# A change to a kernel

A Trainium2 kernel in raw Bass. Each change is traced through the code before it is run; then its result is given, and at the end why.

## The inputs

From the reference program:

~~~python
D_MODEL = 1024
BATCH = 1
SEQ = 512
DEPTH = 1
N_META = 16
CHUNK = 128
ROPE_BASE = 10000.0
EPS = 1e-6
MLA_HEADS = 8
MLA_Q_LORA = 384
MLA_KV_LORA = 256
MLA_NOPE = 64
MLA_ROPE = 32
MLA_V = 64
MLA_QK = MLA_NOPE + MLA_ROPE
RET_HEADS = 8
RET_DK = 64
RET_DV = 128
PEER_HEADS = 8
PEER_NKEYS = 128
PEER_EXPERTS = PEER_NKEYS * PEER_NKEYS
PEER_DQ = 128
PEER_TOPK = 16
PEER_BLOCK = 256
IN_SIZES = (MLA_Q_LORA, MLA_KV_LORA, MLA_ROPE, RET_HEADS * RET_DK, RET_HEADS * RET_DK,
            RET_HEADS * RET_DV, RET_HEADS * RET_DV, D_MODEL, D_MODEL)
IN_WIDTH = sum(IN_SIZES)
GLA_HEADS = 4
GLA_DK = 64
GLA_DV = 128
GLA_GATE_RANK = 16
GLA_GATE_TAU = 16.0
GLA_CHUNK = 64
GLA_QK = GLA_HEADS * GLA_DK
GLA_V = GLA_HEADS * GLA_DV
ATTN_HEADS = 8
ATTN_HEAD_DIM = 64
ATTN_DIM = ATTN_HEADS * ATTN_HEAD_DIM
DILATED_PAIRS = ((128, 1), (512, 4), (2048, 16))
ATTN_BLOCK = 128
MIX_WIDTH = GLA_V + ATTN_DIM
IN_WIDTH_2 = sum(IN_SPLITS)
D_FF = 2816
CONV_WIDTH = 3
N_MOD = 6
def setup_inputs(seed=0):
    out = dict(first_inputs(seed))
    for name, value in second_inputs(seed + 1).items():
        if name != "x":
            out[name + "_2"] = value
    return out
def setup_inputs(seed=0):
    import zlib
    import numpy as np
    out = dict(_drawn_inputs(seed))
    spreads = {}
    factors = {'g_q_lora': 7.537,
     'g_kv_lora': 6.575,
     'g_qk_q': 7.953,
     'g_qk_k': 7.256,
     'g_ret_gn': 3.468,
     'norm1_g_2': 8.0,
     'gla_b_gate_2': 8.0,
     'gla_norm_g_2': 8.0,
     'q_norm_g_2': 8.0,
     'k_norm_g_2': 8.0,
     'norm2_g_2': 8.0,
     'conv_b_2': 8.0}
    for name, (base, spread) in spreads.items():
        noise = np.random.default_rng([zlib.crc32(name.encode()), seed]).standard_normal(out[name].shape)
        drawn = base * np.exp(spread * noise) if base else spread * noise
        out[name] = __import__('jax').numpy.asarray(drawn.astype(out[name].dtype))
    for name, factor in factors.items():
        out[name] = (out[name] * factor).astype(out[name].dtype)
    return out
~~~

## The kernel

This version passes the check below. Parts that the changes do not touch are left out, as marked.

~~~python
from contextlib import ExitStack
import numpy as np
import concourse.bass as bass
from concourse import mybir
from concourse.alu_op_type import AluOpType as ALU
ACT = mybir.ActivationFunctionType
AX = mybir.AxisListType
F32 = mybir.dt.float32
F32R = mybir.dt.float32r
U32 = mybir.dt.uint32
P = 128
D = 1024
KD = D // P
SEQ = 512
NT = SEQ // P
META = 16
KEYS = SEQ + META
# ... lines 18 to 25 left out
GLA_H, GLA_DK, GLA_DV, GLA_CHUNK, GLA_RANK, GLA_TAU = 4, 64, 128, 64, 16, 16.0
DIL_H, DIL_E = 8, 64
DFF = 2816
NF = DFF // P
def shape_constants():
# ... lines 31 to 50 left out
    col = np.arange(KEYS)[None, :]
# ... lines 52 to 64 left out
    keep = np.ones((P, SEQ), np.float32)
# ... lines 66 to 86 left out
    def tensor(self, program):
        program(self.nc.tensor)
    def vector(self, program):
        program(self.nc.vector)
    def scalar(self, program):
        program(self.nc.scalar)
    def sync(self, program):
        program(self.nc.sync)
    def gpsimd(self, program):
        program(self.nc.gpsimd)
# ... lines 97 to 134 left out
class Tables:
    def __init__(self, ph, **tables):
        self.tiles = {name: ph.sb(name, shape) for name, (shape, _) in tables.items()}
        self.loads = [(self.tiles[name][:], src) for name, (_, src) in tables.items()]
    def __getitem__(self, name):
        return self.tiles[name]
# ... lines 141 to 146 left out
class Side:
    BANKS = 2
    def __init__(self, gather, first, count, units):
        self.gather, self.first, self.count, self.units = gather, first, count, units
    def steps(self, u):
        if not 0 <= u < self.units:
            return range(0)
        return range(self.first + self.count * u // self.units, self.first + self.count * (u + 1) // self.units)
    def vector(self, dve, u):
        for s in self.steps(u):
            self.gather.vector(dve, s)
    def scalar(self, act, u):
        for s in self.steps(u):
            self.gather.scalar(act, s)
    def tensor(self, pe, u):
        for s in self.steps(u):
            self.gather.tensor(pe, s)
    def gpsimd(self, pool, u):
        u = min(max(u, 0), self.units - 1)
        self.gather.fetch_to(pool, self.steps(u).start)
class Alone:
    BANKS = 0
    def vector(self, dve, u):
        pass
    def scalar(self, act, u):
        pass
    def tensor(self, pe, u):
        pass
    def gpsimd(self, pool, u):
        pass
ALONE = Alone()
def norm_transpose(nc, name, consts, resid, hs, gain_dram, meta=None, mod=None, load=None, tokens=range(NT), early=(), keep=None, side=ALONE):
    ident, half = consts["ident"], consts["half"]
    with Phase(nc, name) as ph:
# ... lines 181 to 187 left out
        xn = ph.sb("xn", [P, 2, D]) if keep is None else keep
        slots = 2 if keep is None else NT
        whole = ph.sb("whole", [P, 2, KD, P])
# ... lines 191 to 193 left out
            ph.sem(n) for n in ("early_landed", "gained", "sums", "means", "roots", "scaled", "turned"))
        act_out, dve_out, hi_made, lo_made, lo_dve, ready, dve_link = (
# ... lines 196 to 201 stand in the diff
            sp.dma_start(gain[:], gain_dram).then_inc(gained, 16)
            if load is not None:
                x_dram, meta_dram = load
                for t in range(NT):
                    sp.dma_start(resid[:, t, :], x_dram[t * P:(t + 1) * P, :]).then_inc(loaded[t], 16)
# ... lines 207 to 209 left out
        def _(act):
            for i, (t, rows, col) in enumerate(tiles):
# ... lines 212 to 216 left out
            for i, (t, rows, col) in enumerate(tiles):
                act.wait_ge(turned, 2 * i + 1)
                if i >= 2:
                    act.wait_ge(lo_made, i - 1)
                    act.wait_ge(lo_dve, i - 1)
                for k in range(4):
                    ins = act.activation(whole[:, i % 2, k, 0:rows], tp[:, (2 * i) % 4, k * P:k * P + rows], ACT.Identity,
# ... lines 224 to 227 left out
                act.activation(hs[:, 0, :, col:col + rows], whole[:, i % 2, :, 0:rows], ACT.Copy).then_inc(hi_made, 1)
                side.scalar(act, i)
        @block.gpsimd
        def _(pool):
            def split(i):
                t, rows, col = tiles[i]
                pool.wait_ge(hi_made, i + 1)
                pool.tensor_tensor(hs[:, 1, 0:4, col:col + rows], whole[:, i % 2, 0:4, 0:rows],
                                   hs[:, 0, 0:4, col:col + rows].bitcast(F32), ALU.subtract).then_inc(lo_made, 1)
# ... lines 237 to 246 stand in the diff
            link = Link(dve, dve_link)
            dve.wait_ge(gained, 16)
# ... lines 249 to 256 left out
            n = len(tiles)
            for i in range(n + 2):
                if i < n:
                    t, rows, col = tiles[i]
# ... lines 261 to 263 left out
                    if i >= 2 and keep is None:
                        dve.wait_ge(turned, 2 * (i - 1))
                    dve.tensor_scalar(xn[0:rows, i % slots, :], src(t, rows), rstd[0:rows, t:t + 1], None, ALU.mult).then_inc(scaled, 1)
                if 1 <= i <= n:
                    t, rows, col = tiles[i - 1]
                    dve.wait_ge(turned, 2 * i)
                    if i >= 3:
                        dve.wait_ge(lo_made, i - 2)
                        dve.wait_ge(lo_dve, i - 2)
                    for k in range(4):
                        ins = dve.tensor_scalar(whole[:, (i - 1) % 2, 4 + k, 0:rows], tp[:, (2 * i - 1) % 4, k * P:k * P + rows],
                                                fac[:, 4 + k:5 + k], shift[:, 4 + k:5 + k], ALU.mult, ALU.add)
                    ins.then_inc(dve_out, 1)
# ... lines 277 to 287 stand in the diff
                pe.wait_ge(scaled, i + 1)
                if i >= 2:
# ... lines 290 to 293 left out
                if i >= 2:
                    pe.wait_ge(dve_out, i - 1)
                for k in range(4, 8):
                    ins = pe.transpose(tp[:, (2 * i + 1) % 4, (k - 4) * P:(k - 4) * P + rows], xn[0:rows, i % slots, k * P:(k + 1) * P], ident[0:rows, 0:rows])
                ins.then_inc(turned, 1)
                side.tensor(pe, i)
class HeadNorm:
    FIRST, STEP = 2 * KD + 5, 3
    TURN, TAKE = 2, 8
    BANKS = 2
    def sync(self, sp, u):
# ... lines 305 to 307 left out
    def __init__(self, ph, consts, aq, ak, gains, qT, kT, n, side):
        H = DIL_H
        self.ident, self.side = consts["ident"], side
# ... lines 311 to 317 left out
    def item(self, u, after=0):
        j, rest = divmod(u - after - self.FIRST, self.STEP)
        return j if rest == 0 and 0 <= j < len(self.items) else None
    def scalar(self, act, u, T):
        j = self.item(u)
        if j is not None:
            src, c, t = self.items[j]
            if j >= 1:
                act.wait_ge(self.summed, j)
            act.activation(self.sq[:], src[:, t, :], ACT.Square).then_inc(self.squared, 1)
        j = self.item(u, self.TAKE)
        if j is not None:
            src, c, t = self.items[j]
            act.wait_ge(self.turned, j + 1)
            act.activation(self.dst[c][:, :, t * P:(t + 1) * P], T[:, j % 2, :].rearrange("p (c q) -> p c q", q=P), ACT.Copy,
                           scale=self.gains[c][:, 0:1]).then_inc(self.copied, 1)
    def vector(self, dve, u):
        j = self.item(u)
        if j is not None:
            dve.wait_ge(self.squared, j + 1)
            dve.tensor_reduce(self.ss8[:, j, :], self.sq[:].rearrange("p (h e) -> p h e", e=DIL_E), AX.X, ALU.add).then_inc(self.summed, 1)
            dve.wait_ge(self.summed, j + 1)
            dve.tensor_scalar(self.ms8[:, j, :], self.ss8[:, j, :], 1.0 / DIL_E, EPS, ALU.mult, ALU.add).then_inc(self.means, 1)
        j = self.item(u, self.TURN - 1)
        if j is not None:
            src, c, t = self.items[j]
            x = src[:, t, :].rearrange("p (h e) -> p h e", e=DIL_E)
            dve.wait_ge(self.roots, j + 1)
            dve.tensor_tensor(x, x, bc(self.rstd8[:, j, :], 2, DIL_E), ALU.mult).then_inc(self.normed, 1)
    def gpsimd(self, pool):
        for j in range(len(self.items)):
            self.side.gpsimd(pool, self.FIRST + self.STEP * j + self.TURN - 1)
            pool.wait_ge(self.means, j + 1)
            pool.tensor_tensor(self.rstd8[:, j, :], self.ms8[:, j, :], self.half[:, 0:DIL_H], ALU.pow).then_inc(self.roots, 1)
    def tensor(self, pe, u, T):
        j = self.item(u, self.TURN)
        if j is not None:
            src, c, t = self.items[j]
            pe.wait_ge(self.normed, j + 1)
            if j >= 2:
                pe.wait_ge(self.copied, j - 1)
            for k in range(4):
                ins = pe.transpose(T[:, j % 2, k * P:(k + 1) * P], src[:, t, k * P:(k + 1) * P], self.ident[:])
            ins.then_inc(self.turned, 1)
class Modulation:
    BANKS, SLOTS, EVERY = 0, 2, 5
    def __init__(self, ph, space, b_ada, mod, w_ada):
        self.ada = [space[:, 2 * r:2 * r + 2, :].rearrange("p a n -> p (a n)") for r in range(self.SLOTS)]
        self.cond, self.junk = (space[:, a:a + 2, :].rearrange("p a n -> p (a n)") for a in (4, 6))
        self.b_ada, self.mod, self.w_ada = b_ada, mod, w_ada
        self.rows = 6 * KD
# ... lines 369 to 384 left out
    def scalar(self, act, u, T):
        if u == 0:
            act.activation(self.cond, self.cond, ACT.Silu).then_inc(self.active, 1)
    def finish(self, act):
        act.wait_ge(self.summed, self.rows)
    def vector(self, dve, u):
        for j in self.rows_at(u):
            if j == 0:
                dve.wait_ge(self.active, 1)
            dve.wait_ge(self.landed[j % self.SLOTS], 16 * (j // self.SLOTS + 1))
            if j >= 1:
                dve.wait_ge(self.summed, j)
            dve.tensor_tensor_reduce(self.junk, self.ada[j % self.SLOTS], self.cond, 1.0, 0.0, ALU.mult, ALU.add, self.mod[:, j:j + 1]).then_inc(self.summed, 1)
            if j == self.rows - 1:
                dve.wait_ge(self.summed, self.rows)
                dve.tensor_tensor(self.mod[:], self.mod[:], self.b_ada[:], ALU.add)
    def gpsimd(self, pool):
        pass
    def tensor(self, pe, u, T):
        pass
# ... lines 405 to 407 left out
def project(nc, name, hs, jobs, ring, early=(), guest=None, yields=None, tokens=SEQ, side=ALONE):
    CUT = 4
    AHEAD = 0 if side.BANKS else 3
    with Phase(nc, name) as ph:
        raw = ring.raw
        RAW = raw.shape[1]
        cut = ph.sb("cut", [P, CUT, 2, BANK], F32R)
        NB = 8 - guest.BANKS - side.BANKS
        acc = ph.ps("acc", [P, NB + guest.BANKS, BANK])
        T = acc[:, NB:, :]
        landed = [ph.sem(f"landed{i}") for i in range(RAW)]
        early_landed, hi_made, lo_made, used, done, tok_out, feat_out = (
            ph.sem(n) for n in ("early_landed", "hi_made", "lo_made", "used", "done", "tok_out", "feat_out"))
        units = [(i, k) for i in range(len(jobs)) for k in range(KD)]
# ... lines 422 to 432 left out
        def freed(u):
            i, k = units[u]
# ... lines 435 to 437 left out
        def _(sp):
            for u, (i, k) in enumerate(units):
                if u < RAW:
                    continue
                sp.wait_ge(lo_made, u - RAW + 1)
# ... lines 443 to 450 left out
        def _(pe):
            for u, (i, k) in enumerate(units):
# ... lines 453 to 455 left out
                pe.wait_ge(lo_made, u + 1)
                for j, dst in enumerate(outs[i]):
# ... lines 458 to 461 left out
                    if out[0] == "tok":
                        rows, col, _ = dst
                        bank = acc[0:rows, o % NB, 0:n]
                        pe.matmul(bank, hs[:, 0, k, col:col + rows], hi[:, 0:n], start=first, stop=False)
                        pe.matmul(bank, hs[:, 0, k, col:col + rows], lo[:, 0:n], start=False, stop=False)
                        ins = pe.matmul(bank, hs[:, 1, k, col:col + rows], hi[:, 0:n], start=False, stop=last)
                    else:
                        c = slice(j * P, min((j + 1) * P, n))
                        bank = acc[0:c.stop - c.start, o % NB, 0:tokens]
                        pe.matmul(bank, hi[:, c], hs[:, 0, k, 0:tokens], start=first, stop=False)
                        pe.matmul(bank, hi[:, c], hs[:, 1, k, 0:tokens], start=False, stop=False)
                        ins = pe.matmul(bank, lo[:, c], hs[:, 0, k, 0:tokens], start=False, stop=last)
# ... lines 474 to 480 left out
        def _(dve):
# ... lines 482 to 488 left out
            for u, (i, k) in enumerate(units):
                n = jobs[i][0].shape[1]
                dve.wait_ge(hi_made, u + 1)
                dve.tensor_tensor(cut[:, u % CUT, 1, 0:n], raw[:, u % RAW, 0:n], cut[:, u % CUT, 0, 0:n].bitcast(F32),
                                  ALU.subtract).then_inc(lo_made, 1)
# ... lines 494 to 499 left out
        def _(act):
# ... lines 501 to 509 left out
            for u, (i, k) in enumerate(units):
# ... lines 511 to 523 left out
def out_project(nc, name, actT, w_dram, kchunks, resid, ring, gate=None, out_dram=None, tiles=range(NT), side=ALONE):
    R = 2
    n = len(tiles)
    NO = 2 * n
    TOK = n * P
    with Phase(nc, name) as ph:
        raw = ring.raw
        wcut = ph.sb("wcut", [P, R, 2, D], F32R)
        acut = ph.sb("acut", [P, R, 2, TOK], F32R)
        tmp = ph.sb("tmp", [P, 2, BANK])
        acc = ph.ps("acc", [P, NO, BANK])
# ... lines 535 to 540 stand in the diff
            for c in range(R, kchunks):
                sp.wait_ge(lo_made, c - R + 1)
                sp.dma_start(raw[:, c % R, :], w_dram[c * P:(c + 1) * P, :]).then_inc(landed[c % R], 16)
            if out_dram is not None:
                for i, t in enumerate(tiles):
                    sp.wait_ge(added, 2 * (i + 1))
                    sp.dma_start(out_dram[t * P:(t + 1) * P, :], resid[:, t, :]).then_inc(stored, 16)
                sp.wait_ge(stored, 16 * n)
        @block.scalar
        def _(act):
            for c in range(kchunks):
                if c >= R:
                    act.wait_ge(landed[c % R], 16 * (c // R))
# ... lines 554 to 560 stand in the diff
                i, h = divmod(o, 2)
                rows, cols = slice(i * P, (i + 1) * P), slice(h * BANK, (h + 1) * BANK)
# ... lines 563 to 565 left out
                return pe.matmul(acc[:, o, :], acut[:, r, 1, rows], wcut[:, r, 0, cols], start=False, stop=(c == kchunks - 1))
            for c in range(kchunks - R):
# ... lines 568 to 581 stand in the diff
        @block.vector
        def _(dve):
            for c in range(kchunks):
                r = c % R
# ... lines 586 to 592 stand in the diff
                dve.wait_ge(done, o + 1)
                if gate is None:
                    dve.tensor_tensor(dst, acc[:, o, :], dst, ALU.add).then_inc(added, 1)
                else:
                    dve.tensor_tensor(tmp[:, o % 2, :], acc[:, o, :], gate[:, h * BANK:(h + 1) * BANK], ALU.mult).then_inc(gated, 1)
                    dve.wait_ge(gated, o + 1)
                    dve.tensor_tensor(dst, tmp[:, o % 2, :], dst, ALU.add).then_inc(added, 1)
def attention(nc, name, consts, qT, kT, v, vmeta, table, meta, scale, oT, early, tiles=range(NT), side=ALONE, fetch=True):
    ident = consts["ident"]
    t0, NG = tiles[0], len(tiles)
    NJ = tiles[-1] + 1
# ... lines 604 to 608 left out
    with Phase(nc, name) as ph:
# ... lines 610 to 623 left out
        units = [(h, n) for h in range(H) for n in tiles]
# ... lines 625 to 631 left out
        def _(pe):
            def score(u):
                h, n = units[u]
# ... lines 635 to 643 left out
            def turn(u):
                h, n = units[u]
# ... lines 646 to 670 left out
            n_u = len(units)
            for u in range(n_u + 4):
                if u < n_u:
                    score(u)
                if 2 <= u <= n_u + 1:
# ... lines 676 to 682 stand in the diff
                h, n = units[u]
                L = meta + (n + 1) * P
# ... lines 685 to 692 left out
            def norm(u):
                h, n = units[u]
# ... lines 695 to 703 left out
            n_u = len(units)
            for u in range(n_u + 6):
                if u < n_u:
                    bias(u)
                if 1 <= u <= n_u:
# ... lines 709 to 715 stand in the diff
                h, n = units[u]
                L = meta + (n + 1) * P
# ... lines 718 to 724 left out
            def copy(u):
                h, n = units[u]
# ... lines 727 to 731 left out
                if meta and n == tiles[-1]:
                    act.wait_ge(turned_m, u + 1)
                    act.activation(probTm[0:meta, h % 2, :], M[0:meta, :], ACT.Copy).then_inc(copied_m, 1)
            n_u = len(units)
            for u in range(n_u + 2):
                if u < n_u:
# ... lines 738 to 744 stand in the diff
    with Phase(nc, "ret") as ph:
        decay = ph.sb("decay", [P, H, SEQ])
# ... lines 747 to 767 left out
        jobs = [(rq, t, P, qT, t * P) for t in range(NT)] + [(rk, t, P, kT, t * P) for t in range(NT)] + [(rk, NT, META, kT, SEQ)]
# ... lines 769 to 789 left out
        def _(dve):
# ... lines 791 to 809 left out
            def norm(h):
# ... lines 811 to 821 left out
                for n in range(NT):
                    ins = dve.tensor_scalar(yn[:, h % 2, n, :], Y[:, h % 2, n * P:(n + 1) * P], mv[:, h, n, 0:1], rstd[:, h, n:n + 1], ALU.subtract, ALU.mult)
                ins.then_inc(normed, 1)
            def gate(h):
# ... lines 826 to 828 left out
            for h in range(H + 3):
# ... lines 830 to 833 left out
                if h >= 3:
                    gate(h - 3)
# ... lines 836 to 916 left out
        jobs = [(0, t, P) for t in range(NT)] + [(1, t, P) for t in range(NT)] + [(1, NT, META)]
# ... lines 918 to 1053 left out
def merge(nc, oT, ygT, zaT, zrT, w_mla_dram, w_ret_dram, ring, early):
    KO, KY = 4, KD
    chunk_loads = merge_loads(w_mla_dram, w_ret_dram)
    with Phase(nc, "merge") as ph:
# ... lines 1058 to 1064 left out
        R = ph.ps("R", [P, 2, BANK])
# ... lines 1066 to 1107 left out
        def _(dve):
            def split(c):
                dve.wait_ge(w_hi, c + 1)
                dve.tensor_tensor(wcut[:, c % N, 1], raw[:, c % N], wcut[:, c % N, 0].bitcast(F32), ALU.subtract).then_inc(w_lo, 1)
            split(0)
            for k in range(KO + KY):
                dve.wait_ge(a_hi, k + 1)
                dve.tensor_tensor(acut[:, 1, k, :], oT[:, k, :] if k < KO else ygT[:, k - KO, :], acut[:, 0, k, :].bitcast(F32), ALU.subtract).then_inc(a_lo, 1)
# ... lines 1116 to 1129 left out
def peer_query(nc, xs, xtok, gain_row, qT, ring, tables):
# ... lines 1131 to 1133 left out
    with Phase(nc, "query") as ph:
        raw = ring.raw
        cut = ph.sb("cut", [P, CUT, 2, KU, P], F32R)
        acc = ph.ps("acc", [P, 2, BANK])
        names = ("early_landed", "hi_made", "lo_made", "used", "copied", "gained")
        early_landed, hi_made, lo_made, used, copied, gained = (ph.sem(n) for n in names)
# ... lines 1140 to 1158 left out
        def _(dve):
            for u in range(UNITS):
                dve.wait_ge(hi_made, u + 1)
                dve.tensor_tensor(cut[:, u % CUT, 1], part(u), cut[:, u % CUT, 0].bitcast(F32), ALU.subtract).then_inc(lo_made, 1)
# ... lines 1163 to 1166 left out
        def _(pe):
            for u in range(UNITS):
                c = u // 2
                pe.wait_ge(lo_made, u + 1)
# ... lines 1171 to 1179 left out
class TopK:
# ... lines 1181 to 1209 left out
    def vector(self, dve, link, t, i):
# ... lines 1211 to 1217 left out
        if stage == 0:
            if j == 0:
                dve.wait_ge(self.scored, t + 1)
            hs = slice(4 * (j % 2), 4 * (j % 2) + 4)
# ... lines 1222 to 1250 left out
        elif stage == 13:
            dve.tensor_tensor(self.shifted[:], top[:], bc(top[:, :, 0], 2, K), ALU.subtract).then_inc(self.shiftd, 1)
# ... lines 1253 to 1289 left out
        self.consts, self.xtok, self.resid, self.uv_dram = consts, xtok, resid, uv_dram
# ... lines 1291 to 1319 left out
    def vector(self, dve, s):
        n = s
        if n < self.N:
            dve.wait_ge(self.landed[n % self.RW], 16 * (n // self.RW + 1))
            u = self.w[:, n % self.RW, 0, :]
            dve.tensor_tensor_reduce(u, u, self.xtok[:, n // PICKS, :], 1.0, 0.0,
                                     ALU.mult, ALU.add, self.col(self.dots, n)).then_inc(self.dotted, 1)
        n = s - 2
        if 0 <= n < self.N and not self.on_pe(n):
            before = n - self.products(n)
            dve.wait_ge(self.weighed, n + 1)
            if before:
                dve.wait_ge(self.folded, before)
            y = self.resid[:, n // PICKS, :]
            dve.scalar_tensor_tensor(y, self.w[:, n % self.RW, 1, :], self.col(self.a, n), y, ALU.mult, ALU.add).then_inc(self.folded, 1)
        t, k = divmod(s - 2, PICKS)
        if k == 0 and t >= 1:
            dve.wait_ge(self.used, self.products(t * PICKS))
            if t * PICKS - self.products(t * PICKS):
                dve.wait_ge(self.folded, t * PICKS - self.products(t * PICKS))
            for h in range(2):
                dst = self.resid[:, t - 1, h * BANK:(h + 1) * BANK]
                dve.tensor_tensor(dst, self.Y[:, h, :], dst, ALU.add).then_inc(self.added, 1)
    def scalar(self, act, s):
        n = s
        if n >= self.N:
            return
        act.wait_ge(self.dotted, n + 1)
        act.activation(self.col(self.gel, n), self.col(self.dots, n), ACT.Gelu).then_inc(self.gelued, 1)
        act.wait_ge(self.gelued, n + 1)
        act.activation(self.col(self.a, n), self.col(self.gel, n), ACT.Copy, scale=self.col(self.gates, n)).then_inc(self.weighed, 1)
        if self.on_pe(n):
            i = self.products(n)
            act.wait_ge(self.weighed, n + 1)
            if i >= self.RD:
                act.wait_ge(self.used, i - self.RD + 1)
            act.activation(self.diag[:, i % self.RD, :], self.consts["ident"][:], ACT.Copy, scale=self.col(self.a, n)).then_inc(self.diaged, 1)
    def tensor(self, pe, s):
        n = s - 1
        if not 0 <= n < self.N or not self.on_pe(n):
            return
        t, k = divmod(n, PICKS)
        i = self.products(n)
        pe.wait_ge(self.diaged, i + 1)
        pe.wait_ge(self.landed[n % self.RW], 16 * (n // self.RW + 1))
        if k == 0 and t >= 1:
            pe.wait_ge(self.added, 2 * t)
        last = self.products((t + 1) * PICKS) - 1
        for h in range(2):
            ins = pe.matmul(self.Y[:, h, :], self.diag[:, i % self.RD, :], self.w[:, n % self.RW, 1, h * BANK:(h + 1) * BANK],
                            start=(k == 0), stop=(i == last))
        ins.then_inc(self.used, 1)
# ... lines 1372 to 1453 left out
        self.rows = ph.sb("rows", [P, 2, D])
        self.kT = ph.sb("kT", [P, 4, SEQ])
        self.av = ph.sb("av", [P, NT, 512])
        self.state = ph.sb("state", [P, 2, GLA_DV])
class Pacer:
    def __init__(self, gather, first):
        self.gather, self.next = gather, first
    def take(self, count, units):
        count = min(count, self.gather.STEPS - self.next)
        self.next += count
        return Side(self.gather, self.next - count, count, units)
def peer_and_front(nc, consts, resid, mod, d, kept):
    HALF = (0, 1)
    STANDALONE = 2 * PICKS + 3
    with Phase(nc, "peer") as ph:
# ... lines 1469 to 1471 left out
        with Phase(nc, "peerx") as ph2:
# ... lines 1473 to 1475 left out
            norm_transpose(nc, "n2", consts, resid, xs, d["g_ffn"], early=[ring, tables], keep=xtok)
# ... lines 1477 to 1479 left out
        gather = Gather(ph, consts, xtok, resid, d["peer_uv"])
        pick(nc, gather, qT, tables["keys"], tables["iota"], mod, kept.rows, STANDALONE)
        pacer = Pacer(gather, STANDALONE)
        second_front(nc, consts, resid, mod, d, kept, HALF, xtok[:, 0:2, :], qT[:].rearrange("p h q -> p (h q)"), pacer)
        finish_gather(nc, gather, pacer.next)
def first_mixer(nc, consts, resid, mod, d):
    with Phase(nc, "m1") as ph:
# ... lines 1487 to 1496 left out
        with Phase(nc, "m1r") as ph2:
# ... lines 1498 to 1500 left out
            with Phase(nc, "m1h") as ph3:
                hs = ph3.sb("hs", [P, 2, KD, KEYS], F32R)
                mod_tables = Tables(ph3, b_ada=([P, 6 * KD], d["b_ada"]))
                ring = Early(ph3.sb("raw", [P, KD, BANK]), project_loads([(d["w_in"][:, 0:MLA_QL], None)]))
                with Phase(nc, "m1x") as ph4:
                    meta = ph4.sb("meta", [META, D])
                    norm_transpose(nc, "n1", consts, resid, hs, d["g_mix"], meta=meta, load=(d["x"], d["meta"]), early=[ring, mod_tables, Early(zaT, lambda z: [(z[:, 4:6, :].rearrange("p a n -> p (a n)"), d["c"].partition_broadcast(P))])])
# ... lines 1508 to 1521 left out
                project(nc, "p1", hs, jobs, ring, [ret_tables], guest, yields=8)
            retention(nc, consts, rq, rk, rv, rgT, ret_tables["g_ret"], ret_tables["rope_ret"], d["c_decay"], d["c_decay_meta"], [mla_tables])
        oT = ph.sb("oT", [P, 4, SEQ])
        out_ring = Early(ph.sb("out_ring", [P, 2, D]), out_loads(d["w_mix_out"]))
# ... lines 1526 to 1535 left out
        merge(nc, oT, rgT, zaT, zrT, d["w_mla_out"], d["w_ret_out"], merge_ring, [out_ring])
        out_project(nc, "o1", zaT, d["w_mix_out"], KD, resid, out_ring)
def gla(nc, name, consts, qkT, v, lowT, grT, tables, mixT, state, group, early, side=ALONE):
    ident = consts["ident"]
    H, C = GLA_H, GLA_CHUNK
    NT = len(group)
    TOK = NT * P
    NC = TOK // C
    first, last = group[0] == 0, (group[-1] + 1) * P == SEQ
    NS = NC - 1 if last else NC
    with Phase(nc, name) as ph:
        wg, bg, gn, mask, keep = (tables[n] for n in ("wg", "bg", "gn", "mask", "keep"))
# ... lines 1548 to 1574 left out
        q, k = qkT[:, 0:2, :], qkT[:, 2:4, :]
# ... lines 1576 to 1581 left out
        def _(sp):
            load_early(sp, early_landed, early)
# ... lines 1584 to 1590 stand in the diff
        def _(act):
            act.wait_ge(logits, 1)
# ... lines 1593 to 1598 left out
            act.wait_ge(exped, 1)
            act.activation(absz[:], absz[:], ACT.Ln, bias=1.0).then_inc(logged, 1)
# ... lines 1601 to 1615 stand in the diff
                act.wait_ge(attended, t + 1)
# ... lines 1617 to 1623 stand in the diff
            dve.wait_ge(logits, 1)
            dve.wait_ge(absed, 1)
# ... lines 1626 to 1629 left out
            dve.wait_ge(mined, 1)
            dve.wait_ge(logged, 1)
# ... lines 1632 to 1651 stand in the diff
                m = n - 1
                for c in range(2):
                    up = U[:, m % 2, (m // 2) * 2 * P + c * P:(m // 2) * 2 * P + (c + 1) * P]
                    dst = st[:, n, c, :] if n < NC else state[:, c, :]
# ... lines 1656 to 1662 stand in the diff
                    dve.wait_ge(attended, t - 1)
                for odd in range(2):
# ... lines 1665 to 1676 left out
            def gate(t):
                dve.wait_ge(oturned, t + 1)
# ... lines 1679 to 1691 stand in the diff
            for c in range(2):
                ins = pe.matmul(S[:, c, 0:TOK], wg[:, c, :], lowT[0:GLA_RANK, :], start=True, stop=True)
# ... lines 1694 to 1705 stand in the diff
                for h in range(H):
                    c0 = (n // 2) * 2 * P + (h // 2) * P
# ... lines 1708 to 1714 stand in the diff
                if t >= 1:
                    pe.wait_ge(masked, t)
# ... lines 1717 to 1733 left out
            def turn(t):
# ... lines 1735 to 1738 left out
                    pe.wait_ge(stated, NS)
                for h in range(H):
# ... lines 1741 to 1753 stand in the diff
def ffn_up(nc, hs, w_dram, cw, cb, gT, ring, early):
    R = 2
    steps = NF // R
    with Phase(nc, "ffn") as ph:
        raw = ring.raw
        cut = ph.sb("cut", [P, R, 2, 2, KD, P], F32R)
# ... lines 1760 to 1763 left out
        names = ("early_landed", "hi_made", "lo_made", "done", "biased", "tap1", "conved", "silued", "out")
        early_landed, hi_made, lo_made, done, biased, tap1, conved, silued, out = (ph.sem(x) for x in names)
        block = ph.block()
        @block.sync
        def _(sp):
            def load(r, i):
                sp.dma_start(raw[:, r], w_dram[bass.ds(i * R + r, 1)].rearrange("o p g k n -> (o p) g k n")).then_inc(landed[r], 16)
            with sp.Fori(1, steps) as i:
                for r in range(R):
                    sp.wait_ge(lo_made, (i - 1) * R + r + 1)
# ... lines 1774 to 1776 left out
        def _(pe):
            def chunk(r, i):
                pe.wait_ge(lo_made, i * R + r + 1)
                for g in range(2):
                    bank = acc[:, 2 * r + g, :]
                    for k in range(KD):
                        pe.matmul(bank, cut[:, r, 0, g, k, :], hs[:, 0, k, :], start=(k == 0), stop=False)
                        pe.matmul(bank, cut[:, r, 0, g, k, :], hs[:, 1, k, :], start=False, stop=False)
                        ins = pe.matmul(bank, cut[:, r, 1, g, k, :], hs[:, 0, k, :], start=False, stop=(k == KD - 1))
# ... lines 1786 to 1822 left out
        def _(dve):
            def split(r, i):
                dve.wait_ge(hi_made, i * R + r + 1)
                dve.tensor_tensor(cut[:, r, 1], raw[:, r], cut[:, r, 0].bitcast(F32), ALU.subtract).then_inc(lo_made, 1)
# ... lines 1827 to 1848 left out
def second_front(nc, consts, resid, mod, d, kept, group, space, inputs, pacer=None):
    n = len(group)
    TOK = n * P
    cols = slice(group[0] * P, group[0] * P + TOK)
    seen = (group[-1] + 1) * P
    name = f"m2{group[0]}"
    part = lambda i: mod[:, i * KD:(i + 1) * KD]
    side = (lambda count, units: pacer.take(count, units)) if pacer is not None else (lambda count, units: ALONE)
    with Phase(nc, name) as ph:
        feature_major = lambda j: inputs[:, j * 4 * TOK:(j + 1) * 4 * TOK].rearrange("p (c q) -> p c q", q=TOK)
        qT, qkT, grT = (feature_major(j) for j in range(3))
        gv = inputs[:, 12 * TOK:].rearrange("p (t e) -> p t e", t=n)
        head_gains = Tables(ph, g_q=([P, 1], d["q_norm_g"]), g_k=([P, 1], d["k_norm_g"]))
        aq, ak = space[:, :, 0:512], space[:, :, 512:]
        mixT = space.rearrange("p t n -> p (t n)").rearrange("p (k q) -> p k q", k=KD)
        with Phase(nc, name + "g") as ph2:
            gla_tables = Tables(ph2, wg=([GLA_RANK, 2, P], d["gla_w_gate"].rearrange("r (c p) -> r c p", p=P)), bg=([P, 2], d["gla_b_gate"]),
                                gn=([P, 1], d["gla_norm_g"]), mask=([P, P], d["c_gla_mask"]), keep=([P, TOK], d["c_scan_keep"][:, 0:TOK]))
            lowT = ph2.sb("lowT", [GLA_RANK, TOK])
            with Phase(nc, name + "h") as ph3:
# ... lines 1869 to 1875 stand in the diff
                c_att = 3 * 512 + GLA_RANK
                for c, width, o in ((c_att, 512, tok(lambda i: aq[:, i, :])), (c_att + 512, 512, tok(lambda i: ak[:, i, :])),
                                    (c_att + 1024, 512, tok(lambda i: kept.av[:, group[i], :])),
                                    (0, 512, feat(ACT.Copy, qkT)), (512, 512, tok(lambda i: gv[:, i, :])), (1024, 512, feat(ACT.Silu, grT)),
# ... lines 1880 to 1895 stand in the diff
        gT = ph.sb("gT", [P, NF, SEQ])
        out_ring = Early(ph.sb("down_ring", [P, 2, D]), out_loads(d["w_down"]))
        with Phase(nc, "m2f") as ph2:
            ring = Early(ph2.sb("raw", [P, 2, 2, KD, P]), ffn_loads(d["w_up"]))
            conv = Tables(ph2, cw=([P, NF * 6], d["conv_w"].rearrange("p i g j -> p (i g j)")), cb=([P, NF * 2], d["conv_b"].rearrange("p i g -> p (i g)")))
            hs = ph2.sb("hs", [P, 2, KD, SEQ], F32R)
            norm_transpose(nc, "n4", consts, resid, hs, d["norm2_g"], mod=(part(4), part(3)), early=[ring, conv])
            ffn_up(nc, hs, d["w_up"], conv["cw"], conv["cb"], gT, ring, [out_ring])
        out_project(nc, "o3", gT, d["w_down"], NF, resid, out_ring, gate=kept.rows[:, 1, :], out_dram=out)
def program(nc, d, out, stop=9):
    Phase.past, Phase.gathering = [], False
    with Phase(nc, "all") as ph:
        resid = ph.sb("resid", [P, NT, D])
# ... lines 1909 to 1911 left out
        consts = {"ident": ident, "half": half}
        with Phase(nc, "c") as ph2:
            s = ph2.sem("consts")
# ... lines 1915 to 1922 left out
        first_mixer(nc, consts, resid, mod, d)
        if stop > 1:
            with Phase(nc, "kept") as ph2:
                kept = Kept(ph2)
                peer_and_front(nc, consts, resid, mod, d, kept)
                with Phase(nc, "late") as ph3:
                    second_front(nc, consts, resid, mod, d, kept, (2, 3), ph3.sb("space", [P, 2, D])[:], ph3.sb("inputs", [P, 4 * D])[:])
                second_ffn(nc, consts, resid, mod, d, kept, out)
        if stop < 4:
            with Phase(nc, "dump") as ph2:
# ... lines 1933 to 1935 left out
                def _(sp):
                    sp.dma_start(out.rearrange("(t p) n -> p t n", p=P), resid[:]).then_inc(s, 16)
                    sp.wait_ge(s, 16)
def lay_out(inputs):
# ... lines 1940 to 1956 left out
    o["w_in_2"], o["w_out_2"], o["w_down"] = a["w_in_2"][0], a["w_out_2"][0], a["w_down_2"][0]
# ... lines 1958 to 1978 left out
~~~

## The check

Each version is built for the chip and then run in the instruction-level simulator with its race detector on. The run must end, and the outputs must be finite and agree with the reference within bounds. A version can fail by a data race, a semaphore race, a deadlock, NaN or inf, wrong values, a read of memory that it has not written, or a refusal by the build. The simulator fills memory that was never written with NaN and refuses most reads of bytes that still belong to an earlier tile.

## Change 1, to the kernel above

~~~diff
--- before.py
+++ after.py
@@ -196,6 +196,7 @@
             ph.sem(n) for n in ("act_out", "dve_out", "hi_made", "lo_made", "lo_dve", "ready", "dve_link"))
         tiles = [(t, P, i * P) for i, t in enumerate(tokens)] + ([(NT, META, SEQ)] if meta is not None else [])
         src = lambda t, rows: resid[:, t, :] if t < NT else meta[0:META, :]
+        first_half = 0 if side.BANKS else 4
         block = ph.straight()
         @block.sync
         def _(sp):
@@ -237,10 +238,9 @@
             for i, (t, rows, col) in enumerate(tiles):
                 if i >= 3:
                     split(i - 3)
-                side.gpsimd(pool, i - 1)
                 pool.wait_ge(means, i + 1)
                 pool.tensor_tensor(rstd[0:rows, t:t + 1], ms[0:rows, t:t + 1], half[0:rows, t:t + 1], ALU.pow).then_inc(roots, 1)
-            for i in range(max(0, len(tiles) - 3), len(tiles)):
+            for i in range(max(0, len(tiles) - 3), len(tiles) if first_half == 4 else 0):
                 split(i)
         @block.vector
         def _(dve):
@@ -277,11 +277,11 @@
                 if i >= 2:
                     t, rows, col = tiles[i - 2]
                     dve.wait_ge(hi_made, i - 1)
-                    dve.tensor_tensor(hs[:, 1, 4:, col:col + rows], whole[:, (i - 2) % 2, 4:, 0:rows],
-                                      hs[:, 0, 4:, col:col + rows].bitcast(F32), ALU.subtract).then_inc(lo_dve, 1)
-                if 1 <= i <= n:
-                    side.vector(dve, i - 1)
-            dve.wait_ge(lo_made, n)
+                    dve.tensor_tensor(hs[:, 1, first_half:, col:col + rows], whole[:, (i - 2) % 2, first_half:, 0:rows],
+                                      hs[:, 0, first_half:, col:col + rows].bitcast(F32), ALU.subtract).then_inc(lo_dve, 1)
+                    side.vector(dve, i - 2)
+            if first_half:
+                dve.wait_ge(lo_made, n)
         @block.tensor
         def _(pe):
             for i, (t, rows, col) in enumerate(tiles):
@@ -535,6 +535,7 @@
         landed = [ph.sem(f"landed{i}") for i in range(R)]
         hi_made, lo_made, used, done, gated, added, stored = (
             ph.sem(n) for n in ("hi_made", "lo_made", "used", "done", "gated", "added", "stored"))
+        units = lambda c: (2 * c, 2 * c + 1) if c < kchunks - R else (2 * (kchunks - R) + c - (kchunks - R),)
         block = ph.straight()
         @block.sync
         def _(sp):
@@ -554,7 +555,8 @@
                     act.wait_ge(used, c - R + 1)
                 act.activation(acut[:, c % R, 0, :], actT[:, c, :], ACT.Copy)
                 act.activation(wcut[:, c % R, 0, :], raw[:, c % R, :], ACT.Copy).then_inc(hi_made, 1)
-                side.scalar(act, c)
+                for u in units(c):
+                    side.scalar(act, u)
         @block.tensor
         def _(pe):
             def product(o, c):
@@ -568,14 +570,18 @@
                 pe.wait_ge(lo_made, c + 1)
                 for o in range(NO):
                     ins = product(o, c)
+                    if o == NO // 2 - 1:
+                        side.tensor(pe, 2 * c)
                 ins.then_inc(used, 1)
-                side.tensor(pe, c)
+                side.tensor(pe, 2 * c + 1)
             LEAD = min(5, NO - 1)
             pe.wait_ge(lo_made, kchunks - 1)
+            side.tensor(pe, 2 * (kchunks - R))
             for o in range(NO + LEAD):
                 if o < NO:
                     product(o, kchunks - 2)
                 if o == LEAD:
+                    side.tensor(pe, 2 * (kchunks - R) + 1)
                     pe.wait_ge(lo_made, kchunks)
                 if o >= LEAD:
                     product(o - LEAD, kchunks - 1).then_inc(done, 1)
@@ -586,7 +592,8 @@
                 dve.wait_ge(hi_made, c + 1)
                 dve.tensor_tensor(acut[:, r, 1, :], actT[:, c, :], acut[:, r, 0, :].bitcast(F32), ALU.subtract)
                 dve.tensor_tensor(wcut[:, r, 1, :], raw[:, r, :], wcut[:, r, 0, :].bitcast(F32), ALU.subtract).then_inc(lo_made, 1)
-                side.vector(dve, c)
+                for u in units(c):
+                    side.vector(dve, u)
             for o in range(NO):
                 i, h = divmod(o, 2)
                 dst = resid[:, tiles[i], h * BANK:(h + 1) * BANK]
@@ -676,7 +683,8 @@
                     turn(u - 2)
                 if u >= NG + 3 and (u - 3) % NG == 0 and (u - 3) // NG <= H:
                     values((u - 3) // NG - 1)
-                side.tensor(pe, u)
+                if u % 2:
+                    side.tensor(pe, u // 2)
         @block.vector
         def _(dve):
             def bias(u):
@@ -709,7 +717,8 @@
                     norm(u - 1)
                 if u >= NG + 5 and (u - 5) % NG == 0 and (u - 5) // NG <= H:
                     collect((u - 5) // NG - 1)
-                side.vector(dve, u)
+                if u % 2:
+                    side.vector(dve, u // 2)
         @block.scalar
         def _(act):
             def expo(u):
@@ -738,7 +747,8 @@
                     expo(u)
                 if u >= 2:
                     copy(u - 2)
-                side.scalar(act, u)
+                if u % 2:
+                    side.scalar(act, u // 2)
 def retention(nc, consts, rq, rk, rv, rgT, gain, rope, decay_dram, decay_meta_dram, early):
     ident = consts["ident"]
     H = RET_H
@@ -1584,7 +1594,7 @@
         @block.gpsimd
         def _(pool):
             for t in range(NT):
-                side.gpsimd(pool, 4 + t)
+                side.gpsimd(pool, 7 + t)
                 pool.wait_ge(means, t + 1)
                 pool.tensor_tensor(rstd[:, t, :], ms[:, t, :], consts["half"][:, 0:H], ALU.pow).then_inc(roots, 1)
         @block.scalar
@@ -1601,15 +1611,18 @@
             side.scalar(act, 1)
             act.wait_ge(decays, 2)
             act.activation(e1[:], b[:], ACT.Exp, scale=1.0 / GLA_TAU).then_inc(e1_done, 1)
+            side.scalar(act, 2)
             act.wait_ge(relative, 1)
             act.activation(e4[:], dl[:], ACT.Exp, scale=1.0 / GLA_TAU).then_inc(e4_done, 1)
             act.wait_ge(relative, 2)
             act.activation(e2[:], dm[:], ACT.Exp, scale=1.0 / GLA_TAU).then_inc(e2_done, 1)
             act.activation(e3[:], dm[:], ACT.Exp, scale=-1.0 / GLA_TAU).then_inc(e3_done, 1)
-            side.scalar(act, 2)
+            side.scalar(act, 3)
+            side.scalar(act, 4)
             act.wait_ge(turned, 1)
             act.activation(klT[:], O[:, 0, 0:NT * 2 * P].rearrange("p (t e) -> p t e", t=NT), ACT.Copy).then_inc(copied, 1)
-            side.scalar(act, 3)
+            side.scalar(act, 5)
+            side.scalar(act, 6)
             for t in range(NT):
                 if t >= 1:
                     act.wait_ge(squares, t)
@@ -1617,7 +1630,7 @@
                 for h in range(H):
                     ins = act.activation(junk[:, h, :], out_of(t, h), ACT.Square, accum_out=ssq[:, t, h:h + 1])
                 ins.then_inc(squares, 1)
-                side.scalar(act, 4 + t)
+                side.scalar(act, 7 + t)
         @block.vector
         def _(dve):
             link = Link(dve, dve_link)
@@ -1632,20 +1645,22 @@
             link(dve.tensor_tensor(minz[:], minz[:], absz[:], ALU.subtract))
             for c in range(2):
                 dve.tensor_tensor_scan(b[:, c, :], keep[:, 0:TOK], minz[:, c, :], 0.0, ALU.mult, ALU.add).then_inc(decays, 1)
+            side.vector(dve, 1)
             dve.wait_ge(decays, 2)
             dve.tensor_tensor(chunks(dl), bc(chunks(b)[:, :, C - 1], 2, C), chunks(b), ALU.subtract).then_inc(relative, 1)
             dve.tensor_tensor(chunks(dm), chunks(b), bc(chunks(b)[:, :, C // 2 - 1], 2, C), ALU.subtract).then_inc(relative, 1)
-            side.vector(dve, 1)
+            side.vector(dve, 2)
             dve.wait_ge(e4_done, 1)
             dve.tensor_tensor(kl[:], k, e4[:], ALU.mult).then_inc(kl_done, 1)
             dve.wait_ge(e1_done, 1)
             dve.scalar_tensor_tensor(qe[:].rearrange("p c t -> p (c t)"), q.rearrange("p c t -> p (c t)"), GLA_DK ** -0.5,
                                      e1[:].rearrange("p c t -> p (c t)"), ALU.mult, ALU.mult).then_inc(ready, 1)
+            side.vector(dve, 3)
             dve.wait_ge(e2_done, 1)
             dve.tensor_tensor(qm[:], q, e2[:], ALU.mult).then_inc(ready, 1)
             dve.wait_ge(e3_done, 1)
             dve.tensor_tensor(km[:], k, e3[:], ALU.mult).then_inc(ready, 1)
-            side.vector(dve, 2)
+            side.vector(dve, 4)
             link(dve.memset(st[:, 0], 0.0) if first else dve.tensor_copy(st[:, 0], state[:]))
             dve.wait_ge(updates, 1)
             for n in range(1, NS + 1):
@@ -1656,7 +1671,7 @@
                     ins = dve.scalar_tensor_tensor(dst, st[:, m, c, :], e1[:, c, m * C + C - 1:m * C + C], up, ALU.mult, ALU.add)
                 ins.then_inc(stated, 1)
                 dve.wait_ge(stated, n)
-            side.vector(dve, 3)
+            side.vector(dve, 5)
             def mask_scores(t):
                 dve.wait_ge(scored, t + 1)
                 if t >= 2:
@@ -1679,13 +1694,14 @@
                 dve.scalar_tensor_tensor(mixT[:, 0:H, t * P:(t + 1) * P], U[:, t % 2, :].rearrange("p (h i) -> p h i", i=P), gn[:, 0:1],
                                          grT[:, :, t * P:(t + 1) * P], ALU.mult, ALU.mult).then_inc(gated, 1)
             mask_scores(0)
+            side.vector(dve, 6)
             for t in range(NT):
                 if t + 1 < NT:
                     mask_scores(t + 1)
                 norm(t)
                 if t >= 1:
                     gate(t - 1)
-                side.vector(dve, 4 + t)
+                side.vector(dve, 7 + t)
             gate(NT - 1)
         @block.tensor
         def _(pe):
@@ -1694,12 +1710,14 @@
             ins.then_inc(logits, 1)
             side.tensor(pe, 0)
             side.tensor(pe, 1)
+            side.tensor(pe, 2)
             pe.wait_ge(kl_done, 1)
             for t in range(NT):
                 for c in range(2):
                     ins = pe.transpose(O[:, 0, t * 2 * P + c * P:t * 2 * P + (c + 1) * P], kl[:, c, t * P:(t + 1) * P], ident[:])
             ins.then_inc(turned, 1)
-            side.tensor(pe, 2)
+            side.tensor(pe, 3)
+            side.tensor(pe, 4)
             pe.wait_ge(copied, 1)
             for n in range(NS):
                 r = slice(64 * (n % 2), 64 * (n % 2) + 64)
@@ -1708,7 +1726,7 @@
                     ins = pe.matmul(U[head(h), n % 2, c0:c0 + P], klT[r, n // 2, 64 * h:64 * h + 64],
                                     v[r, n // 2, h * P:(h + 1) * P], start=True, stop=True)
             ins.then_inc(updates, 1)
-            side.tensor(pe, 3)
+            side.tensor(pe, 5)
             pe.wait_ge(ready, 3)
             pe.wait_ge(mined, 1)
             def score(t):
@@ -1741,13 +1759,14 @@
                     ins = pe.transpose(U[:, t % 2, h * P:(h + 1) * P], on[:, t % 2, h, :], ident[:])
                 ins.then_inc(oturned, 1)
             score(0)
+            side.tensor(pe, 6)
             for t in range(NT):
                 if t + 1 < NT:
                     score(t + 1)
                 attend(t)
                 if t >= 1:
                     turn(t - 1)
-                side.tensor(pe, 4 + t)
+                side.tensor(pe, 7 + t)
             turn(NT - 1)
 def ffn_loads(w_dram):
     return lambda raw: [(raw[:, r], w_dram[r]) for r in range(2)]
@@ -1869,7 +1888,7 @@
                 hs = ph3.sb("hs", [P, 2, KD, TOK], F32R)
                 ring = Early(ph3.sb("raw", [P, 6 if pacer is not None else KD, BANK]), project_loads([(d["w_in_2"][:, 3 * 512 + GLA_RANK:4 * 512 + GLA_RANK], None)]))
                 norm_transpose(nc, name + "n", consts, resid, hs, d["norm1_g"], mod=(part(1), part(0)), tokens=group, early=[ring, head_gains],
-                               keep=space, side=side(10, n))
+                               keep=space, side=side(14, n))
                 tok = lambda dst: ("tok", [(P, i * P, dst(i)) for i in range(n)])
                 feat = lambda fn, dst: ("feat", fn, [dst[:, j, :] for j in range(4)])
                 jobs = []
@@ -1880,16 +1899,16 @@
                                     (1536, GLA_RANK, ("feat", ACT.Copy, [lowT[:, :]]))):
                     jobs.append((d["w_in_2"][:, c:c + width], o))
                 with Phase(nc, name + "i") as ph4:
-                    beside = side(125, len(jobs) * KD)
+                    beside = side(85, len(jobs) * KD)
                     guest = HeadNorm(ph4, consts, aq, ak, (head_gains["g_q"], head_gains["g_k"]), qT, kept.kT[:, :, cols], n, beside)
                     project(nc, name + "p", hs, jobs, ring, [gla_tables], guest, tokens=TOK, side=beside)
-            gla(nc, name + "l", consts, qkT, gv, lowT, grT, gla_tables, mixT, kept.state, group, [], side(30, 4 + n))
+            gla(nc, name + "l", consts, qkT, gv, lowT, grT, gla_tables, mixT, kept.state, group, [], side(50, 7 + n))
         dilated = Tables(ph, table=([P, DIL_H, seen], d["c_dilated"][:, :, SEQ - seen:]))
         out_ring = Early(ph.sb("out_ring", [P, 2, D]), out_loads(d["w_out_2"]))
         at = lambda x: lambda h: x[64 * (h % 2):64 * (h % 2) + 64, h // 2, :]
         attention(nc, name + "a", consts, at(qT), at(kept.kT), kept.av, None, dilated, 0, DIL_E ** -0.5, mixT[:, 4:8, :], [out_ring],
-                  tiles=group, side=side(35, DIL_H * n + 2))
-        out_project(nc, name + "o", mixT, d["w_out_2"], KD, resid, out_ring, gate=kept.rows[:, 0, :], tiles=group, side=side(45, KD - 2))
+                  tiles=group, side=side(52, DIL_H * n // 2 + 1))
+        out_project(nc, name + "o", mixT, d["w_out_2"], KD, resid, out_ring, gate=kept.rows[:, 0, :], tiles=group, side=side(45, 2 * KD - 2))
 def second_ffn(nc, consts, resid, mod, d, kept, out):
     part = lambda i: mod[:, i * KD:(i + 1) * KD]
     with Phase(nc, "m2") as ph:
~~~

### Trace

1. Hunks in order.
 - `norm_transpose`, setup: `first_half = 0 if side.BANKS else 4`. Pool: `side.gpsimd(pool, i - 1)` is removed and the tail `split` loop is emptied when `first_half` is 0. Vector: the low-half subtract covers `first_half:`, `side.vector` moves from `i - 1` to `i - 2`, and the wait on `lo_made` becomes conditional.
 - `out_project`: `units(c)` gives two side units per chunk for most chunks; this touches the scalar, tensor and vector streams.
 - `attention`: side units run on odd `u` only, as `u // 2`, on three engines.
 - `gla`: seven units before the `t` loop instead of four, on four engines.
 - `second_front`: counts become 14, 85, 50, 52 and 45, with matching unit numbers.

2. Low halves in `norm_transpose`. With the gather beside it, `tokens=group` is (0, 1) and `meta` is None, so `tiles` has 2 entries and n = 2. Does any engine still wait for a `lo_made` that nobody increments? Pool's `if i >= 3: split(i - 3)` never runs, and `range(0, 0)` is empty, so `lo_made` stays 0. ACT waits on it only under `if i >= 2`, with i in 0, 1. Vector waits only under `if i >= 3` inside `1 <= i <= n`, so i is at most 2. The final wait is under `if first_half:`. No wait remains.

3. Is `hs[:, 1, 0:]` complete and ordered? Vector at i = 2 and 3 waits `hi_made` 1 and 2, which ACT raises after writing `hs[:, 0, :, col:col + rows]` from all eight planes of `whole`. The subtract therefore reads finished planes, and its SBUF operands have matching `[P, 8, 128]` shapes. ALONE has BANKS 0, so every other call keeps the 4/4 split.

4. Fetches in `norm_transpose`. The removed call clamped u to 0 for both i = 0 and i = 1, so it only ever asked for `fetch_to(first)`. The next request comes from `HeadNorm.gpsimd`. `fetch_to` and the Phase handover are left out. `out_project` carries 45 steps with no printed Pool program, which suggests that Pool may run ahead across phases. No fault is drawn from this removal.

5. The moved `side.vector` in `norm_transpose`. `side(14, 2)` gives 7 steps per unit: unit 0 is steps first..first+6, with first = `STANDALONE` = 2·PICKS + 3. Each engine in its own order:
 - PE, i = 0: transposes bring `turned` to 2 (two increments per tile, as ACT's `2 * i + 1` and Vector's `2 * i` require), then `side.tensor(pe, 0)`. PE, i = 1: `turned` 3 and 4, then unit 1.
 - ACT, i = 0: `whole`, `hi_made` 1, then `side.scalar(act, 0)`.
 - Vector, i = 1: `dve.wait_ge(turned, 2)`, `dve_out` 1; the side call that used to follow is gone. Vector, i = 2: first `dve.wait_ge(turned, 2 * i)`, which is 4, then `dve_out` 2, then `hi_made` 1, the subtract, and only then `side.vector(dve, 0)`.

6. Can PE reach `turned` 4? Between 2 and 3 it must pass `side.tensor(pe, 0)`. For steps first..first+6 that handles n = first-1..first+5, and for each n with `on_pe(n)` it executes `pe.wait_ge(self.diaged, i + 1)`. `diaged` for n is raised by ACT at step n, after `act.wait_ge(self.dotted, n + 1)`. `dotted` n + 1 comes from Vector's step n. The item n = first-1 belongs to the earlier phase, but n = first..first+5 all lie in Vector's unit 0.

7. Vector's unit 0 sits behind `turned` 4, `turned` 4 sits behind PE's unit 0, and PE's unit 0 sits behind `diaged`, hence `dotted`, from Vector's unit 0. That closes a cycle if any of n = first..first+5 goes to PE. Does PE's reorder window break it? The Trainium skill states that only LDWEIGHTS is pulled ahead and that matmuls start and complete in program order, so tile 1's transposes cannot pass the blocked product. In the earlier code `side.vector(dve, 0)` followed `turned` 2 at i = 1, before the wait for 4, and no cycle existed.

8. Is one of those six items on PE? The body of `on_pe` is left out. `start=(k == 0)` in the matmul implies that k = 0 of each token goes to PE. The six items have k = 3..8 within their token. Any even spacing of at most 6 has a member there, and multiples of 2 through 8 all hit k = 4, 5, 6, 7 or 8. Only a sparser or unusual choice would escape. Sharing the fold is the purpose of the PE path, so a hit is very likely.

9. `out_project`, kchunks = 8, R = 2, NO = 4, LEAD = 3. `units` yields (0,1)..(10,11) for c = 0..5, then 12 and 13: 14 units, matching `2 * KD - 2`. PE runs 2c in mid-chunk, 2c + 1 after it, 12 after `lo_made` 7, and 13 at o = 3 before `lo_made` 8. Vector reaches unit 13 after its own split of chunk 7. That needs `hi_made` 8, whose ACT wait is `used` 6, given by chunk 5 before unit 11 on PE. ACT and Vector both reach each unit without needing a later PE action, so this closes.

10. `attention`, NG = 2, 16 units. ACT loops to u = 17, so `u // 2` reaches 8; PE reaches 9 and Vector 10. `side(52, 9)` has units 0..8, and larger indices return `range(0)`. All three engines run every unit at the same u, after that u's own work, which reaches back to earlier turns as before. No new crossing is visible in the printed lines.

11. `gla`, 9 units. Unit 2: PE runs it before `kl_done`, ACT after e1, Vector after `relative`; e1 needs only `decays` 2, raised earlier. Units 3 and 4: Vector needs e1..e4, which ACT makes before its unit 3; PE's `turned` needs only `kl_done`, given before Vector's unit 3. Unit 5 follows `copied`, `updates` and `stated`, in a chain that does not turn back. Unit 6 follows `score(0)` on PE and `mask_scores(0)` on Vector. The rest is the old pattern shifted by three.

12. Weighing: the remaining hunks keep a consistent order. The norm phase of the first half has a circular wait: PE in unit 0 on `diaged`, ACT on `dotted`, Vector on `turned` 4. It does not depend on timing, only on one PE item among six consecutive picks. Before it on this path nothing else fails. The expectation is that the version hangs there; the residual doubt is the unseen `on_pe`.

Verdict before the run: it deadlocks (chance of passing: 7 in 100).

### Result

The version deadlocked.

~~~text
DeadlockException: Deadlock detected!
simulate(): machine quiescent with 21 timeline(s) still parked — deadlock:
  core 0 I-11177: parked on SemWait { wait: SyncWait { sync_type: semaphore, id: 110, ant_name: Some("peer_dotted"), wait_mode: sem_ge_imm, wait_value: Some(260), wait_reg: None }, receive_overhead_ns: 8 }
  core 0 I-11293: parked on SemWait { wait: SyncWait { sync_type: semaphore, id: 123, ant_name: Some("m20n_turned"), wait_mode: sem_ge_imm, wait_value: Some(4), wait_reg: None }, receive_overhead_ns: 7 }
[cut]
~~~

## Trying a fix

Steps 5 to 7 found it: `peer_dotted` 260 is item 259, `STANDALONE` with PICKS 128, first of unit 0, and `m20n_turned` 4 is Vector's wait ahead of `side.vector(dve, i - 2)`. Unit 0 must follow `turned` 2, as `i - 1` gives. The other parked timelines are cut.

~~~diff
--- before.py
+++ after.py
@@ -280,5 +280,6 @@
                     dve.tensor_tensor(hs[:, 1, first_half:, col:col + rows], whole[:, (i - 2) % 2, first_half:, 0:rows],
                                       hs[:, 0, first_half:, col:col + rows].bitcast(F32), ALU.subtract).then_inc(lo_dve, 1)
-                    side.vector(dve, i - 2)
+                if 1 <= i <= n:
+                    side.vector(dve, i - 1)
             if first_half:
                 dve.wait_ge(lo_made, n)
~~~

Vector again runs unit 0 at i = 1, before its wait for `turned` 4, so ACT gets `dotted` 260 and PE gets `diaged`. The subtract of tile 0 needs `hi_made` 1, which ACT gives before unit 0; tile 1's needs only unit 0 done. What remains open is the removed fetch with 14 steps in this phase, whose left-out body may need it, and the denser `gla` units. Pool likely runs ahead, so a pass is expected. Chance of passing: 84 in 100.

The patched version passed the check.

The run confirms that Vector's unit 0 ahead of its wait for `turned` 4 ends the deadlock; the patched version was not run on a chip. The patch cures the fault and gives up only the later place of Vector's side units. "must follow `turned` 2" is not enough, since Vector's unit 0 followed it in the failed version too: with PE's unit 0 left between `turned` 2 and 3, it must also precede the wait for 4. Tile 1's subtract also needs `turned` 3, through `hi_made` 2. Pool running ahead was a guess at left-out lines.

## Why change 1 failed

A unit of side work on one engine may not stand behind a wait that another engine satisfies only after its own copy of that unit, when that copy itself waits, directly or through a third engine, for the first engine's unit. The order follows from the printed waits and each engine's program order; that PE was the one held on `diaged` is inferred, since its parked timeline is cut and `on_pe` is left out. The original kernel was protected by Vector's place for unit 0, at i = 1.

A chip would hang too (not run): the waits are in the program, and the Trainium skill says that matmuls start in program order, with only LDWEIGHTS pulled ahead.

The trace in hindsight. Steps 5 to 7 decided it and hold.
Step 1 is wrong in "on four engines" for `gla`: the units before the `t` loop run on scalar, vector and tensor, while the Pool hunk changes only `7 + t` inside its loop.
Step 8 rested on the left-out `on_pe`; the hang makes a PE pick among n = 259 to 264 likely. Step 4 rested on the left-out `fetch_to`. The patched version leaves the Pool call removed, keeps the changes of steps 9 to 11 and passes, so those doubts close in the simulator, though no run tested these hunks alone.

To carry over. When interleaved side work is moved later on one engine, check whether it now sits behind a wait that another engine satisfies only after its own copy of the same unit, and whether that copy needs, directly or through a third engine, the unit that was moved; if both hold, put it back ahead of that wait, or move the other engine's copy as well.
